# A change to a kernel

A Trainium2 kernel in raw Bass. Each change is traced through the code before it is run; then its result is given, and at the end why.

## The inputs

From the reference program:

~~~python
D_MODEL = 1024
BATCH = 1
SEQ = 256
DEPTH = 1
CTX_LEN = 256
GRID_W = 64
D_RNN = 1024
RNN_HEADS = 4
RNN_HEAD_DIM = D_RNN // RNN_HEADS
CONV_W = 4
LRU_C = 8.0
D_POOL = 1024
POOL_WINDOWS = (2, 4, 8, 16)
POOL_GROUP = D_POOL // len(POOL_WINDOWS)
IN_COLS = 2 * D_RNN + D_POOL + 2 * D_MODEL
N_EXPERTS = 32
TOP_K = 4
D_FF = 1024
SWIGLU_LIMIT = 7.0
SWIGLU_ALPHA = 1.702
EPS = 1e-6
kernel_name = 'hybrid_rglru_pool_moe_block'
_drawn_inputs = setup_inputs
def setup_inputs(seed: int = 0) -> dict:
    key = jax.random.key(seed)
    ks = iter(jax.random.split(key, 40))
    f32 = jnp.float32
    L = DEPTH
    def nrm(shape, scale):
        return jax.random.normal(next(ks), shape, f32) * scale
    def gain(shape):
        return 1.0 + 0.05 * jax.random.normal(next(ks), shape, f32)
    u = jax.random.uniform(next(ks), (L, 2, D_RNN), f32, minval=0.9, maxval=0.999)
    a0 = u ** (1.0 / LRU_C)
    lam = jnp.log(a0) - jnp.log1p(-a0)
    return {
        'x': nrm((BATCH, SEQ, D_MODEL), 1.0),
        'c': nrm((BATCH, D_MODEL), 1.0),
        'ctx': nrm((BATCH, CTX_LEN, D_MODEL), 1.0),
        'c_ctx': nrm((D_MODEL,), 1.0),
        'w_mod': nrm((L, D_MODEL, 6 * D_MODEL), 0.5 * D_MODEL ** -0.5),
        'b_mod': nrm((L, 6 * D_MODEL), 0.02),
        'norm_pre_mix': gain((L, D_MODEL)),
        'norm_post_mix': gain((L, D_MODEL)),
        'norm_pre_ffn': gain((L, D_MODEL)),
        'norm_post_ffn': gain((L, D_MODEL)),
        'w_in': nrm((L, D_MODEL, IN_COLS), D_MODEL ** -0.5),
        'conv_w': nrm((L, CONV_W, D_RNN), CONV_W ** -0.5),
        'conv_b': nrm((L, D_RNN), 0.02),
        'lru_wa': nrm((L, 2, RNN_HEADS, RNN_HEAD_DIM, RNN_HEAD_DIM), RNN_HEAD_DIM ** -0.5),
        'lru_ba': nrm((L, 2, D_RNN), 0.02),
        'lru_wx': nrm((L, 2, RNN_HEADS, RNN_HEAD_DIM, RNN_HEAD_DIM), RNN_HEAD_DIM ** -0.5),
        'lru_bx': nrm((L, 2, D_RNN), 0.02),
        'lru_lambda': lam,
        'pool_w': nrm((L, len(POOL_WINDOWS), POOL_GROUP, POOL_GROUP), POOL_GROUP ** -0.5),
        'pool_scale': 1.0 + 0.1 * jax.random.normal(next(ks), (L, D_POOL), f32),
        'w_rnn_proj': nrm((L, D_RNN, D_MODEL), D_RNN ** -0.5),
        'w_pool_proj': nrm((L, D_POOL, D_MODEL), D_POOL ** -0.5),
        'w_out': nrm((L, D_MODEL, D_MODEL), D_MODEL ** -0.5),
        'router_w': nrm((L, D_MODEL, N_EXPERTS), D_MODEL ** -0.5),
        'router_b': nrm((L, N_EXPERTS), 0.01),
        'exp_w1': nrm((L, N_EXPERTS, D_MODEL, 2 * D_FF), D_MODEL ** -0.5),
        'exp_b1': nrm((L, N_EXPERTS, 2 * D_FF), 0.02),
        'exp_w2': nrm((L, N_EXPERTS, D_FF, D_MODEL), D_FF ** -0.5),
        'exp_b2': nrm((L, N_EXPERTS, D_MODEL), 0.02),
    }
def setup_inputs(seed=0):
    import zlib
    import numpy as np
    out = dict(_drawn_inputs(seed))
    spreads = {}
    factors = {'norm_post_ffn': 4.13, 'lru_ba': 8.0, 'lru_bx': 8.0, 'exp_b1': 8.0, 'exp_b2': 8.0}
    for name, (base, spread) in spreads.items():
        noise = np.random.default_rng([zlib.crc32(name.encode()), seed]).standard_normal(out[name].shape)
        drawn = base * np.exp(spread * noise) if base else spread * noise
        out[name] = __import__('jax').numpy.asarray(drawn.astype(out[name].dtype))
    for name, factor in factors.items():
        out[name] = (out[name] * factor).astype(out[name].dtype)
    return out
~~~

## The kernel

This version passes the check below. Parts that the changes do not touch are left out, as marked.

~~~python
from contextlib import ExitStack
import numpy as np
import concourse.bass as bass
from concourse import mybir
F32 = mybir.dt.float32
BF16 = mybir.dt.bfloat16
I32 = mybir.dt.int32
U32 = mybir.dt.uint32
ALU = mybir.AluOpType
ACT = mybir.ActivationFunctionType
AX = mybir.AxisListType
ds = bass.ds
P = 128
D = 1024
KT = D // P
# ... lines 16 to 18 left out
TT = SEQ // P
# ... lines 20 to 22 left out
PAD = 8
PROW = ROW + 2 * PAD
CONV = 4
E = 32
# ... lines 27 to 33 stand in the diff
TWICE = 15
FOURS = [q for q in range(6, E - 2) if not TWICE <= q <= TWICE + 5]
NP = E + 1
FIXED = NP - 2
LAST = (E - 2) * CPI
ITEMS = NP + MORE
EPS = 1e-6
# ... lines 41 to 43 left out
CW = KT * CHUNK
BANK = 512
HALF = 512
# ... lines 47 to 68 left out
def front_plan():
    plan = [("xt", n, "V") for n in range(4)] + [("vec", 0, "V")] + [("xt", n, "A") for n in range(4, 8)]
    plan += [("xr", j, "A") for j in range(4)]
    for s in range(2 * HEADS):
        plan += [("lru", s, None), ("xr", s + 4, "A") if s < 4 else ("xp", s - 4, "A")]
    for kind in ("gg", "mr", "mp"):
        plan += [(kind, c, "A") for c in range(4)]
    plan += [("pw", g, "A") for g in range(4)]
    plan += [("rs", n, "A") for n in range(6)]
# ... lines 78 to 84 stand in the diff
    with ctx:
        def sb(name, shape, dt=F32):
            return ctx.enter_context(nc.sbuf_tensor(name, shape, dt))
        def sem(name):
            return ctx.enter_context(nc.semaphore(name))
        arena = sb("arena", [P, NSLOT * CW])
        def slot(n, w=CW):
            return arena[:, n * CW:n * CW + w]
        vtokb = sb("vtokb", [P, 2048])
        x1b = sb("x1b", [P, 2048])
        temps_at = -(-nc.sbuf_base // 32) * 32
        temps = sb("temps", [P, 4096])
        RB_at = -(-nc.sbuf_base // 32) * 32
        RB = sb("RB", [P, 1408])
        hot = sb("hot", [P, 512])
        b2buf = sb("b2buf", [P, D])
        g2row = sb("g2row", [P, D])
        psum = [ctx.enter_context(nc.psum_tensor(f"bank{b}", [P, BANK], F32)) for b in range(8)]
        ident = sb("ident", [P, P])
        ones = sb("ones", [P, P])
        upper = sb("upper", [P, P])
        slotno = sb("slotno", [P, 512])
        ecol = sb("ecol", [P, 96])
# ... lines 108 to 114 left out
        small = sb("small", [P, 160])
        lamw = sb("lamw", [P, 8 * 16])
        amod = sb("amod", [P, 2 * KT])
        stat = sb("stat", [P, 32])
# ... lines 119 to 122 left out
        rw = sb("rw", [P, KT * E])
        rb = sb("rb", [P, E])
        sh2T = sb("sh2T", [P, KT])
        tabE = sb("tabE", [1, ITEMS], I32)
        tabR = sb("tabR", [1, ITEMS], I32)
        more = sb("more", [1, 1], I32)
        rank = sb("rank", [P, TT * E])
        comb = sb("comb", [P, TT * E])
# ... lines 131 to 134 left out
        m2 = slot(M2)
        ypT = temps[:, 2048:4096].rearrange("p (j t) -> p j t", j=KT)
        mgT = m1.rearrange("p (j t) -> p j t", j=KT)
        hT = vtokb[:, :].rearrange("p (j t) -> p j t", j=KT)
        gT = x1b[:, :].rearrange("p (j t) -> p j t", j=KT)
        x1 = x1b[:, :].rearrange("p (t d) -> p t d", t=TT)
        vtok = vtokb[:, :].rearrange("p (t d) -> p t d", t=TT)
        mG = temps[:, 2048:4096].rearrange("p (t d) -> p t d", t=TT)
        vT = temps[:, 0:2048].rearrange("p (j t) -> p j t", j=KT)
        scratch = slot(M2, D)
        modrow = [temps[:, g * 256:(g + 1) * 256] for g in range(2)]
        modw = [slot(n).rearrange("p (k n) -> p k n", k=4) for n in MOD_SLOTS]
        iotaI = nc.alloc_sbuf_tensor_at("iotaI", [P, 512], I32, offset=RB_at)
        acc = [slot(ACC), slot(ACC + 1)]
        row = {"g1": slot(ROWS_AT, D), "sc2": arena[:, ROWS_AT * CW + D:(ROWS_AT + 1) * CW], "sh2": b2buf[:, :], "g2": g2row[:, :]}
        ACC_ROWS = [("g1", "sh2"), ("sc2", "g2")]
# ... lines 151 to 156 left out
        xrp = RB[:, 0:4 * CP].rearrange("p (b s t) -> p b s t", b=2, s=2)
# ... lines 158 to 162 left out
        brow = {g: arena[:, TMP * CW + n * D:TMP * CW + (n + 1) * D] for n, g in enumerate(("g1", "sh2", "sc2", "g2"))}
        nrow = {g: arena[:, TMP * CW + (n + 4) * D:TMP * CW + (n + 5) * D] for n, g in enumerate(("g1", "sc2", "g2"))}
        wpair = [arena[:, n * CW:(n + 2) * CW] for n in PAIRS]
        w1_at = [w.rearrange("p (r n) -> p r n", r=2) for w in wpair]
        w2_at = [w.rearrange("p (r n) -> p r n", r=4) for w in wpair]
        sh2rw = RB[:, 0:KT * E].rearrange("p (k e) -> p k e", k=KT)
# ... lines 169 to 179 stand in the diff
        inc = RB[0:MORE, 864:896]
        combT = RB[0:E, 896:1152]
        posr = RB[0:MORE, 1152:1248].rearrange("p (r e) -> p r e", r=3)
        exc = RB[0:MORE, 1248:1280]
        look = RB[0:MORE, 192:384].rearrange("p (q n) -> p q n", q=2)
        tabf = RB[0:MORE, 384:386]
        turn = RB[0:MORE, 448:480]
# ... lines 187 to 193 stand in the diff
        selw = hot[:, 0:256].rearrange("p (t c) -> p t c", t=TT)
        gt = hot[:, 256:512]
        sel = gt[:, 0:128].rearrange("p (t c) -> p t c", t=TT)
        xg = temps[:, 0:512].rearrange("p (h j c) -> p h j c", h=2, j=4)
        xgt = temps[:, 512:1024]
        glu, sg, lin, yS = (vtokb[:, q * HALF:(q + 1) * HALF] for q in range(4))
        actT = sg.rearrange("p (h j c) -> p h j c", h=2, j=4)
        actf = lin
        vpart = [nc.alloc_sbuf_tensor_at(f"vpart{n}", [P, 2 * D], BF16, offset=temps_at + at)[:, :].rearrange("p (t d) -> p t d", t=TT)
# ... lines 203 to 211 left out
        xres_landed, b2_landed = sem("xres_landed"), sem("b2_landed")
# ... lines 213 to 217 left out
        modrow_ready, coef_read, wo_landed, wo_done = (
            sem(n) for n in ("modrow_ready", "coef_read", "wo_landed", "wo_done"))
# ... lines 220 to 227 left out
        g2_part, g2_summed, g2_ready, y_half = (sem(n) for n in ("g2_part", "g2_summed", "g2_ready", "y_half"))
        sh2_turned, sh2_ready, rb_summed, w_ready, gather_half = (
            sem(n) for n in ("sh2_turned", "sh2_ready", "rb_summed", "w_ready", "gather_half"))
# ... lines 231 to 235 left out
        job_done = sem("job_done")
        read_act, read_dve = sem("read_act"), sem("read_dve")
# ... lines 238 to 245 left out
        ssq2_ready, var2, root2, x1_ready, v_ready, ssq3_ready, var3, root3 = (
            sem(n) for n in ("ssq2_ready", "var2", "root2", "x1_ready", "v_ready", "ssq3_ready", "var3", "root3"))
        neg_max, exps_ready, mask_ready, comb_ready = (
            sem(n) for n in ("neg_max", "exps_ready", "mask_ready", "comb_ready"))
        table_ready, table_done, items_ready = sem("table_ready"), sem("table_done"), sem("items_ready")
        sel_ready, selw_ready, gather_done = sem("sel_ready"), sem("selw_ready"), sem("gather_done")
        glu_ready, sig_ready, act_ready = sem("glu_ready"), sem("sig_ready"), sem("act_ready")
        spread_done, gt_ready, y_ready, scatter_done = (
# ... lines 254 to 259 stand in the diff
        read_at = []
        for kind, n, reader in plan:
            if kind == "lru":
                continue
            number[kind, n] = len(read_at)
# ... lines 265 to 267 left out
        TAIL_BANK = {("rk", 0): 6, ("vt", 2): 0, ("vt", 3): 1, ("lg", 1): 7, ("rk", 1): 6}
        BANK_AFTER = {("rk", 0): ("vt", 1), ("lg", 1): ("lg", 0), ("rk", 1): ("rk", 0)}
        def bank_of(kind, n):
            return psum[TAIL_BANK.get((kind, n), 4 + number[kind, n] % 4)]
        def read_of(kind, n):
            reader, count = read_at[number[kind, n]]
            return (read_act if reader == "A" else read_dve), count
# ... lines 275 to 359 left out
        def _(sp):
            def load_expert(q, e, c):
                s = (q * CPI + c) % WSLOTS
                sp.dma_start((w1_at if c < 4 else w2_at)[s], expert_src(e, c)).then_inc(expert_landed[s], 16)
            def load_by_four(q, e, c):
# ... lines 365 to 367 left out
                elif is_double(q, c):
                    to = arena[:, (PAIRS[s] - 2) * CW:(PAIRS[s] + 2) * CW].rearrange("p (r n) -> p r n", r=4)
                    sp.dma_start(to, four_rows(e, c)).then_inc(expert_landed[s], 16)
                else:
                    r = 2 * (1 - c % 2)
                    sp.dma_start(w1_at[s], four_rows(e, c)[:, r:r + 2, :]).then_inc(expert_landed[s], 16)
            def load_last(e, c):
# ... lines 375 to 380 left out
                sp.dma_start(to[:, 0:m, :], src[:, 0:m, :]).then_inc(tail_half[c], 16)
                if c == 5:
                    sp.dma_start(to[:, 2:3, :], src[:, 2:3, :]).then_inc(tail_third, 16)
                    m = 3
                sp.dma_start(to[:, m:, :], src[:, m:, :]).then_inc(expert_landed[s], 16)
            def load_refill(e, c):
                sp.wait_ge(half_used, 1)
                sp.dma_start(w1_at[0][:, 0:1, :], expert_src(e, c)[:, 0:1, :]).then_inc(half_landed, 16)
                sp.wait_ge(w_used, 1)
                sp.dma_start(w1_at[0][:, 1:2, :], expert_src(e, c)[:, 1:2, :]).then_inc(expert_landed[0], 16)
            def load_mod(g):
                for n in range(4):
                    r = slice(n * 256, (n + 1) * 256)
                    for w in range(2):
                        o = w * D + g * HALF
                        sp.dma_start(modw[2 * (2 * g + n // 2) + w][:, n % 2 * 2:n % 2 * 2 + 2, :],
                                     w_mod[r, o:o + HALF].rearrange("(k p) n -> p k n", p=P)).then_inc(mod_landed[4 * g + n], 16)
            for t in range(4):
                src = I["ctx" if t < 2 else "x"][0, t % 2 * P:(t % 2 + 1) * P, :]
                sp.dma_start(xin[:, t, :], src).then_inc(tokens_landed[t], 16)
            load_vectors(sp, (ROWS1 + ROWS2)[1::2])
            for n, parts in enumerate(chunks):
                if n < 2:
                    load_mod(n)
                if n >= RING:
                    sp.wait_ge(*chunk_used(n - RING))
                at = RING_SLOTS[n % RING] * CW
                for src, o in parts:
# ... lines 409 to 414 left out
                    sp.dma_start(dst, src).then_inc(ring_landed[n % RING], 16)
                if n == chunk_no["pp", 2]:
                    sp.wait_ge(job_done, number["mp", 3] + 1)
                    load_expert(0, 0, 0)
                if n == chunk_no["pp", 3]:
                    sp.wait_ge(job_done, number["pw", 3] + 1)
                    load_expert(0, 0, 1)
                if n == chunk_no["rp", 0]:
                    sp.wait_ge(job_done, number["rs", 5] + 1)
                    sp.wait_ge(g2_part, 1)
                    for c in range(4):
                        sp.dma_start(wo_w[c], I["w_out"][0, c * 256:(c + 1) * 256, :].rearrange(
                            "(k p) n -> p k n", p=P)).then_inc(wo_landed, 16)
            sp.wait_ge(rows_ready, 1)
            load_expert(0, 0, 2)
            load_expert(0, 0, 3)
            sp.wait_ge(*chunk_used(chunk_no["rp", 1]))
            sp.wait_ge(*chunk_used(chunk_no["rp", 2]))
            load_expert(1, 1, 0)
            sp.wait_ge(*chunk_used(chunk_no["rp", 3]))
            load_expert(1, 1, 1)
            sp.dma_start(x1, I["x"][0].rearrange("(t p) d -> p t d", p=P)).then_inc(xres_landed, 16)
            sp.wait_ge(wo_done, 2 * TT)
# ... lines 438 to 445 stand in the diff
                    sp.wait_ge(items_ready, 1)
                e = q if q < FETCHED else sp.value_load(tabE[0:1, q + (q > TWICE):q + (q > TWICE) + 1], min_val=0, max_val=E - 1)
                for c in range(CPI):
# ... lines 449 to 451 left out
                    if n > 0 and not (c and is_double(q, c - 1)):
                        n += int(is_double(q, c))
                        sp.wait_ge(w_used, place_done(n // CPI) * CPI + n % CPI + 1)
# ... lines 455 to 460 left out
            last_item = sp.value_load(more[0:1, 0:1], min_val=0, max_val=MORE - 1) + (NP - 1)
            with sp.Fori(NP - 1, last_item + 1) as i:
                e = sp.value_load(tabE[0:1, ds(i, 1)], min_val=0, max_val=E - 1)
                for c in range(CPI):
                    sp.wait_ge(w_used, (i - 1) * CPI + (c + 1))
                    load_last(e, c)
            for t in range(TT):
                for half in range(2):
                    r = slice(half * HALF, (half + 1) * HALF)
                    sp.wait_ge(out_ready, 2 * t + half + 1)
                    sp.dma_start(out[0, t * P:(t + 1) * P, r], x1[:, t, r]).then_inc(out_written, 16)
            sp.wait_ge(out_written, 16 * 2 * TT)
        @block.gpsimd
        def _(pool):
            g = nc.gpsimd
            chain = [0]
            def link(ins):
                chain[0] += 1
                ins.then_inc(pool_chain, 1)
                pool.wait_ge(pool_chain, chain[0])
# ... lines 481 to 491 left out
            g.tensor_tensor(unit[:, :], unit[:, :], ident[:, 3 * E:4 * E], ALU.add).then_inc(unit_ready, 1)
# ... lines 493 to 506 left out
            for n in range(16):
# ... lines 508 to 510 left out
                if n >= GM_EARLY:
                    pool.wait_ge(job_done, number["gg", 0] + 1 + (n - GM_EARLY))
# ... lines 513 to 515 left out
            for g_row, c in (("g1", 2), ("sh2", 3), ("sc2", 4), ("g2", 5)):
                pool.dma_start(brow[g_row], xrows(I["b_mod"][0:1, c * D:(c + 1) * D])).then_inc(brow_landed, 16)
# ... lines 518 to 528 left out
            def bias_rows_of(e):
                g.tensor_copy(bsel[:, :], unit[:, ds(e, 1)].broadcast_to([P, SLOTS])).then_inc(bsel_ready, 1)
# ... lines 531 to 546 left out
        def _(pe):
            mm = nc.tensor.matmul
            job = [0]
            def start_job(kind, n):
                m = job[0]
                if (kind, n) in TAIL_BANK:
                    if (kind, n) in BANK_AFTER:
                        pe.wait_ge(*read_of(*BANK_AFTER[kind, n]))
                    else:
                        pe.wait_ge(v_ready, 1)
                    return bank_of(kind, n)
                if m >= 4:
                    reader, count = read_at[m - 4]
                    pe.wait_ge(read_act if reader == "A" else read_dve, count)
                return psum[4 + m % 4]
            def end_job(ins):
                job[0] += 1
                ins.then_inc(job_done, 1)
# ... lines 565 to 568 left out
            def wo(t, h, k0=0, k1=KT):
                for k in range(k0, k1):
                    last = mm(psum[2 * t + h][:, :], mgT[:, k, t * P:(t + 1) * P],
                              wo_w[k // 2][:, k % 2, h * HALF:(h + 1) * HALF], start=(k == 0), stop=(k == KT - 1))
                if k1 == KT:
                    last.then_inc(wo_done, 1)
            def fill(b, n, w=BANK):
# ... lines 576 to 584 stand in the diff
                pe.wait_ge(*read_of("vt", 0))
                bank_read(4)
                bias_products()
            def bias_products():
                for q in range(4):
                    h = q % 2
                    mm(psum[4 + q // 2][h * SLOTS:(h + 1) * SLOTS, :], bsel[:, :], b1p[:, q * HALF:(q + 1) * HALF],
                       start=True, stop=False)
            def bank_read(b):
                pe.wait_ge(*read_of(*max((key for key in number if bank_of(*key) is psum[b]), key=lambda key: number[key])))
            def mod_columns(g):
                for k in range(KT):
                    n = 2 * g + k // 4
                    if g == 0 and k == 6:
                        pe.wait_ge(consts_ready, 2)
                        fill(psum[3], 1, 256)
# ... lines 601 to 618 left out
            for kind, n, _ in plan:
# ... lines 620 to 682 left out
                elif kind in ("xp", "gg", "mr", "mp", "rp", "pp"):
                    if kind == "rp" and n == 0:
                        pe.wait_ge(yrnn_ready, 1)
                    if kind == "rp" and n == 3:
                        pe.wait_ge(gates_read, 2 * HEADS)
                        pe.wait_ge(sh2_ready, 1)
                        mm(psum[3][:, 0:E], ones[:, :], sh2sum, start=True, stop=True).then_inc(rb_summed, 1)
                    if kind == "pp" and n == 0:
                        pe.wait_ge(read_act, read_at[number["pw", 3]][1])
# ... lines 692 to 708 left out
                elif kind == "rs":
                    pe.wait_ge(gm_done, 16)
                    end_job(mm(b[:, :], ones[:, :], acc[n // 4][:, n % 4 * HALF:(n % 4 + 1) * HALF], start=True, stop=True))
                elif kind == "vt":
                    t, q = n // 2, n % 2
                    if n == 0:
# ... lines 715 to 719 left out
                        wo(0, 0, 6, KT)
                        wo(0, 1)
                        wo(1, 0)
                        pe.wait_ge(rb_summed, 2)
# ... lines 724 to 736 stand in the diff
                        wo(1, 1, 2, 6)
                        pe.wait_ge(late_landed, 16 * 2)
                    for k in range(KT):
                        if k % 4 == 0:
                            pe.wait_ge(*read_of("vt", 2 * n + k // 4))
                        last = mm(b[:, 0:E], vT[:, k, n * P:(n + 1) * P], rw[:, k * E:(k + 1) * E],
                                  start=(k == 0), stop=(k == KT - 1))
                    end_job(last)
                elif kind == "rk" and n == 0:
                    wo(1, 1, 6, KT)
# ... lines 747 to 753 stand in the diff
                    end_job(mm(b[:, 0:E], upper[:, :], mask[:, 1, :], start=False, stop=True))
                    pe.wait_ge(g2_ready, 2)
                    mm(psum[2][:, 0:E], ones[:, :], mask[:, 0, :], start=True, stop=False)
                    mm(psum[2][:, 0:E], ones[:, :], mask[:, 1, :], start=False, stop=True).then_inc(cnt_done, 1)
            def turn_weights():
                pe.wait_ge(comb_ready, 1)
                pe.wait_ge(*read_of("vt", 2))
                for t in range(TT):
# ... lines 762 to 768 stand in the diff
                    if q:
# ... lines 770 to 775 stand in the diff
            def first_turn(q):
                pe.wait_ge(xgt_ready, q + 1)
                if q:
                    bank_read(7)
                for j in range(2 * q, 2 * q + 2):
                    last = nc.tensor.transpose(psum[1 + 6 * q][:, j * P:(j + 1) * P], xgt[:, q * 256 + j % 2:q * 256 + 256:2], ident[:, :])
# ... lines 782 to 934 left out
            pe.wait_ge(*read_of("vt", 3))
# ... lines 936 to 946 left out
        def _(act):
# ... lines 948 to 950 left out
            def link(ins):
                chain[0] += 1
                ins.then_inc(act_chain, 1)
                act.wait_ge(act_chain, chain[0])
            def job_of(kind, n):
                act.wait_ge(job_done, number[kind, n] + 1)
                return bank_of(kind, n)
            act.wait_ge(consts_ready, 1)
            a.activation(small[:, 100:102], ones[:, 0:2], ACT.Sqrt)
            for t in range(4):
                act.wait_ge(tokens_landed[t], 16)
                a.activation(temps[:, 2048:3072], xin[:, t, :], ACT.Square, accum_out=stat[:, t:t + 1]).then_inc(ssq_ready, 1)
                act.wait_ge(ssq_ready, t + 1)
                if t % 2:
                    act.wait_ge(rstd_var, t // 2 + 1)
                    a.activation(stat[:, 7 + t:9 + t], stat[:, 3 + t:5 + t], ACT.Sqrt).then_inc(rstd_root, 1)
            a.activation(small[:, 102:104], ones[:, 0:2], ACT.Tanh)
            act.wait_ge(*read_of("vec", 0))
            a.activation(small[:, 0:16], vecT[:, 0:16], ACT.Tanh, scale=0.5).then_inc(silu_th, 1)
            for n in range(4, 8):
                b = job_of("xt", n)
                t, q = n // 2, n % 2
                a.activation(uT[:, 4 * q:4 * q + 4, t * P:(t + 1) * P], b[:, :].rearrange("p (j t) -> p j t", j=4),
                             ACT.Copy).then_inc(read_act, 1)
            act.wait_ge(lam_abs, 1)
            a.activation(lamw[:, 16:32], lamw[:, 0:16], ACT.Exp, scale=-1.0).then_inc(lam_exp, 1)
            for g in range(2):
                act.wait_ge(mod_ready, g + 1)
                act.wait_ge(read_act, read_at[number["xt", 7]][1])
                act.wait_ge(read_dve, read_at[number["xt", 3]][1])
# ... lines 981 to 989 left out
            act.dma_start(rb[:, :], I["router_b"].broadcast_to([P, E])).then_inc(late_landed, 16)
            act.wait_ge(consts_ready, 2)
            def take_xr(j):
# ... lines 993 to 995 left out
                a.activation(xrp[:, j % 2, :, 2:2 + CTX], b[:, :].rearrange("p (s t) -> p s t", s=2),
                             ACT.Copy).then_inc(read_act, 1)
# ... lines 998 to 1000 left out
            for s in range(2 * HEADS):
# ... lines 1002 to 1021 left out
                else:
# ... lines 1023 to 1027 left out
                    ins.then_inc(read_act, 1)
            for c in range(4):
                b = job_of("gg", c)
                a.activation(x1b[:, c * 512:(c + 1) * 512], b[:, :], ACT.Copy).then_inc(read_act, 1)
            act.wait_ge(read_act, read_at[number["gg", 3]][1])
            a.activation(x1b[:, :], x1b[:, :], ACT.Gelu_apprx_tanh).then_inc(gelu_ready, 1)
            for kind, dst in (("mr", m1), ("mp", m2)):
                if kind == "mp":
                    act.wait_ge(gm_done, GM_EARLY)
                for c in range(4):
                    b = job_of(kind, c)
                    a.activation(dst[:, c * 512:(c + 1) * 512], b[:, :], ACT.Tanh, scale=0.5).then_inc(read_act, 1)
            for gi in range(4):
                b = job_of("pw", gi)
                for j in range(2):
                    c = COL["pool_scale"] + 2 * gi + j
                    ins = a.activation(ypT[:, 2 * gi + j, :], b[:, j * SEQ:(j + 1) * SEQ], ACT.Copy,
                                       scale=vecT[:, c:c + 1])
                ins.then_inc(read_act, 1)
            for n in range(6):
                b = job_of("rs", n)
                r = row[ACC_ROWS[n // 4][n % 4 // 2]]
                a.activation(r[:, n % 2 * HALF:(n % 2 + 1) * HALF], b[:, :], ACT.Copy).then_inc(read_act, 1)
            a.activation(stat[:, 16:18], ones[:, 0:2], ACT.Sqrt).then_inc(act_warm, 1)
            act.wait_ge(act_warm, 1)
            act.wait_ge(rows_ready, 1)
            for kk in range(KT):
                act.dma_start(sh2T[:, kk:kk + 1], row["sh2"][0:1, kk * P:(kk + 1) * P]).then_inc(sh2_turned, 16)
            act.wait_ge(merged_ready, 4)
            def square_mix(t, h):
                act.wait_ge(wo_done, 2 * t + h + 1)
# ... lines 1059 to 1094 stand in the diff
                    act.wait_ge(gather_half, q + 1)
                    a.activation(xgt[:, r], psum[3 - q][:, r], ACT.Copy).then_inc(xgt_ready, 1)
                for q in range(2):
                    act.wait_ge(xT_done, q + 1)
                    a.activation(xg[:, :, 2 * q:2 * q + 2, :], psum[1 + 6 * q][:, q * 256:(q + 1) * 256].rearrange(
                        "p (j h c) -> p h j c", j=2, h=2), ACT.Copy).then_inc(xg_ready, 1)
            def take_tokens(n):
                act.wait_ge(gather_done, n)
                b = psum[6]
                a.activation(xgt, b[:, :], ACT.Copy).then_inc(xgt_ready, 1)
                act.wait_ge(xT_done, n + 2)
                b = psum[4]
                a.activation(xg, b[:, :].rearrange("p (j h c) -> p h j c", j=4, h=2), ACT.Copy).then_inc(xg_ready, 1)
            def item(i, last=False):
# ... lines 1109 to 1113 left out
                a.activation(gt, psum[5][:, 0:SEQ], ACT.Copy).then_inc(gt_ready, 1)
                if last:
                    a.activation(small[:, 40:42], ones[:, 0:2], ACT.Sqrt).then_inc(act_warm, 1)
                    for q in range(2):
                        act.wait_ge(y_half, q + 1)
                        a.activation(yS[:, q * 256:(q + 1) * 256], psum[6 + q][:, 0:256], ACT.Copy).then_inc(y_ready, 1)
                    return
                act.wait_ge(w_used, i * CPI + CPI)
# ... lines 1122 to 1128 stand in the diff
                a.activation(vpart[1][:, t, :], vtok[:, t, :], ACT.Copy).then_inc(mid_ready, 1)
            for i in range(FIXED):
                item(i)
            act.wait_ge(items_ready, 1)
# ... lines 1133 to 1136 left out
            def square_out(t, half):
# ... lines 1138 to 1141 left out
                a.activation(glu, psum[2 * t + half][:, :], ACT.Square,
                             accum_out=small[:, 32 + n:33 + n]).then_inc(ssq4_ready, 1)
                act.wait_ge(ssq4_ready, 2 * t + (1 if half else 2))
            def root_out(t):
                act.wait_ge(var4, t + 1)
                a.activation(small[:, 40 + t:41 + t], small[:, 38 + t:39 + t], ACT.Sqrt).then_inc(root4, 1)
# ... lines 1148 to 1155 left out
        def _(dve):
            v = nc.vector
            chain = [0]
            def link(ins):
                chain[0] += 1
                ins.then_inc(dve_chain, 1)
                dve.wait_ge(dve_chain, chain[0])
            def job_of(kind, n):
                dve.wait_ge(job_done, number[kind, n] + 1)
                return bank_of(kind, n)
            def col(name, n=0, w=1):
                return vecT[:, COL[name] + n:COL[name] + n + w]
            def take_turned(n):
                t, q = n // 2, n % 2
                b = job_of("xt", n)
                v.tensor_copy(uT[:, 4 * q:4 * q + 4, t * P:(t + 1) * P], b[:, :].rearrange("p (j t) -> p j t", j=4)).then_inc(read_dve, 1)
            for h in range(2):
                dve.wait_ge(ssq_ready, 2 * h + 2)
                v.tensor_scalar(stat[:, 4 + 2 * h:6 + 2 * h], stat[:, 2 * h:2 * h + 2], 1.0 / D, EPS, ALU.mult, ALU.add).then_inc(rstd_var, 1)
                dve.wait_ge(rstd_root, h + 1)
                link(v.reciprocal(stat[:, 8 + 2 * h:10 + 2 * h], stat[:, 8 + 2 * h:10 + 2 * h]))
                for t in range(2 * h, 2 * h + 2):
                    v.tensor_scalar(xin[:, t, :], xin[:, t, :], stat[:, 8 + t:9 + t], None, ALU.mult).then_inc(tok_scaled, 1)
# ... lines 1179 to 1183 left out
            v.tensor_copy(vecT[:, :], b[:, 0:NVEC]).then_inc(read_dve, 1)
# ... lines 1185 to 1196 left out
            def take_mod(g):
# ... lines 1198 to 1209 left out
                dve.wait_ge(read_act, read_at[number["xt", 7]][1])
                dve.wait_ge(read_dve, read_at[number["xt", 3]][1])
# ... lines 1212 to 1236 left out
            def conv(j):
                dve.wait_ge(read_act, read_at[number["xr", j]][1])
# ... lines 1239 to 1302 left out
            for gi in range(4):
                dve.wait_ge(read_act, read_at[number["xp", gi]][1])
# ... lines 1305 to 1328 left out
            v.tensor_tensor(g2row[:, :], acc[1][:, D:2 * D], nrow["g2"], ALU.mult)
            link(v.tensor_tensor(brow["g2"][0:1, :], brow["g2"][0:1, :], nrow["g2"][0:1, :], ALU.mult))
            v.tensor_tensor(g2row[0:1, :], g2row[0:1, :], brow["g2"][0:1, :], ALU.add).then_inc(g2_part, 1)
            dve.wait_ge(read_act, read_at[number["rs", 5]][1])
            for g in ("g1", "sh2", "sc2"):
                ins = v.tensor_tensor(row[g], row[g], brow[g], ALU.add)
            link(ins)
            v.scalar_tensor_tensor(row["g1"], row["g1"], 0.5, nrow["g1"], ALU.mult, ALU.mult)
            v.scalar_tensor_tensor(row["sc2"], row["sc2"], 1.0, nrow["sc2"], ALU.add, ALU.mult).then_inc(rows_ready, 1)
            dve.wait_ge(rows_ready, 1)
            for c in range(4):
                r = slice(c * 512, (c + 1) * 512)
                if c == 0:
                    dve.wait_ge(read_act, read_at[number["mp", 3]][1])
                b = job_of("pp", c)
                v.scalar_tensor_tensor(m2[:, r], m2[:, r], 1.0, b[:, :], ALU.add, ALU.mult).then_inc(read_dve, 1)
            dve.wait_ge(sh2_turned, 16 * KT)
            dve.wait_ge(late_landed, 16 * 2)
            sh = sh2T[:, :].rearrange("p (k e) -> p k e", e=1).broadcast_to([P, KT, E])
            link(v.tensor_tensor(sh2rw, rw[:, :].rearrange("p (k e) -> p k e", k=KT), sh, ALU.mult))
            v.tensor_reduce(sh2sum, sh2rw.rearrange("p k e -> p e k"), AX.X, ALU.add).then_inc(sh2_ready, 1)
            for c in range(4):
                r = slice(c * 512, (c + 1) * 512)
                b = job_of("rp", c)
                v.scalar_tensor_tensor(m1[:, r], m1[:, r], 1.0, b[:, :], ALU.add, ALU.mult).then_inc(read_dve, 1)
                dve.wait_ge(read_dve, read_at[number["rp", c]][1])
# ... lines 1355 to 1357 left out
            def one_hot(e, r, to=selp):
                for t in range(TT):
                    ins = v.tensor_scalar(to[:, t, :], slotno[:, ds(r * 128, SLOTS)], rank[:, ds(e + t * E, 1)], None,
                                          ALU.is_equal)
                ins.then_inc(sel_ready, 1)
            def weighted(e, r):
                for t in range(TT):
# ... lines 1365 to 1402 stand in the diff
                v.scalar_tensor_tensor(lg[:, t, :], b[:, 0:E], stat[:, 26 + t:27 + t], rb[:, :],
# ... lines 1404 to 1414 stand in the diff
                dve.wait_ge(mask_ready, t + 1)
                ins = v.scalar_tensor_tensor(rank_v[:, t, :], b[:, 0:E], 1.0, mask[:, t, :], ALU.add, ALU.mult)
# ... lines 1417 to 1442 stand in the diff
            for r in range(3):
                ins = v.tensor_scalar(ovr[:, r, :], cnt, float(SLOTS * (r + 1)), None, ALU.is_gt)
            link(ins)
            num = ecol[0:MORE, 0:E]
            link(v.tensor_tensor(turn, ovr[:, 0, :], num, ALU.mult))
            link(v.tensor_reduce(pick, turn, AX.X, ALU.max))
# ... lines 1449 to 1451 left out
            link(v.scalar_tensor_tensor(ovr[:, 0, :], num, pick, ovr[:, 0, :], ALU.not_equal, ALU.mult))
            v.tensor_scalar(turn, num, pick, back, ALU.is_equal, ALU.mult)
            v.tensor_scalar(same, num, pick, None, ALU.is_equal)
            link(v.tensor_scalar(place, num, float(TWICE), away, ALU.is_equal, ALU.mult))
# ... lines 1456 to 1469 left out
            v.tensor_reduce(tabf, look, AX.X, ALU.add).then_inc(table_ready, 1)
# ... lines 1471 to 1476 left out
            for t in range(TT):
                dve.wait_ge(high_ready, t + 1)
                v.tensor_tensor(vtok[:, t, :], vtok[:, t, :], vpart[0][:, t, :], ALU.subtract).then_inc(rest_ready, 1)
            for t in range(TT):
                dve.wait_ge(mid_ready, t + 1)
                v.tensor_tensor(vpart[2][:, t, :], vtok[:, t, :], vpart[1][:, t, :], ALU.subtract).then_inc(low_ready, 1)
# ... lines 1483 to 1537 left out
            def variance(t):
                dve.wait_ge(ssq4_ready, 2 * t + 2)
                then(v.tensor_tensor(small[:, 36 + t:37 + t], small[:, 32 + t:33 + t], small[:, 34 + t:35 + t], ALU.add))
                v.tensor_scalar(small[:, 38 + t:39 + t], small[:, 36 + t:37 + t], 1.0 / D, EPS, ALU.mult, ALU.add).then_inc(var4, 1)
# ... lines 1542 to 1548 left out
            dve.wait_ge(g2_ready, 2)
# ... lines 1550 to 1575 left out
~~~

## The check

Each version is built for the chip and then run in the instruction-level simulator with its race detector on. The run must end, and the outputs must be finite and agree with the reference within bounds. A version can fail by a data race, a semaphore race, a deadlock, NaN or inf, wrong values, a read of memory that it has not written, or a refusal by the build. The simulator fills memory that was never written with NaN and refuses most reads of bytes that still belong to an earlier tile. The race detector takes semaphore waits and drains, with what follows from them, as order. Queue order serves between TensorE's matmuls and transposes, except in the row-tile case below; on another engine it does not order a compute instruction's write after an earlier compute instruction's read, whatever the distance. It also counts as data races, when nothing orders them, two engines on one PSUM bank and 32-partition quadrant, reads included; two matmuls from different row tiles of one tiling mode into one bank and quadrant; and two Pool instructions in which different Q7 cores both read or both write the same 16 partitions, the cores being counted from each operand's start partition. A wait on an engine's compute instruction covers its earlier compute instructions. Most reads of SBUF or PSUM bytes last written under another tensor's name are refused, padding included.

## Change 1, to the kernel above

~~~diff
--- before.py
+++ after.py
@@ -27,7 +27,7 @@
 TOPK = 4
 SLOTS = 64
 MORE = 16
-FILL = (3, 1, 2)
+NEVER = 3.0e38
 CPI = 6
 SECOND_BIAS = 9
 FETCHED = 2
@@ -78,7 +78,7 @@
     plan += [("pp", c, "V") for c in range(4)]
     plan += [("rp", c, "V") for c in range(4)]
     for t in range(TT):
-        plan += [("vt", 2 * t, "A"), ("vt", 2 * t + 1, "A"), ("lg", t, "V"), ("rk", t, "V")]
+        plan += [("vt", 2 * t, "A"), ("vt", 2 * t + 1, "V" if t else "A"), ("lg", t, "V"), ("rk", t, "V")]
     return plan
 def build(nc, I, out):
     ctx = ExitStack()
@@ -169,11 +169,10 @@
         sh2sum = RB[:, KT * E:KT * E + E]
         lg = RB[:, 0:64].rearrange("p (t e) -> p t e", t=TT)
         mx = RB[:, 64:80].rearrange("p (t k) -> p t k", t=TT)
-        ixf = RB[:, 80:96].rearrange("p (t k) -> p t k", t=TT)
         ew = RB[:, 96:104].rearrange("p (t k) -> p t k", t=TT)
         mask = RB[:, 128:192].rearrange("p (t e) -> p t e", t=TT)
-        oh = RB[:, 192:448].rearrange("p (t k e) -> p t k e", t=TT, k=TOPK)
-        ohw = RB[:, 448:704].rearrange("p (t k e) -> p t k e", t=TT, k=TOPK)
+        lgr = RB[:, 192:256].rearrange("p (t e) -> p t e", t=TT)
+        ex = RB[:, 256:320].rearrange("p (t e) -> p t e", t=TT)
         cnt = RB[0:MORE, 704:736]
         ovr = RB[0:MORE, 736:832].rearrange("p (r e) -> p r e", r=3)
         ovs = RB[0:MORE, 832:864]
@@ -187,7 +186,6 @@
         place = RB[0:MORE, 480:512]
         same = RB[0:MORE, 544:576]
         pick, away, back = (RB[0:MORE, 512 + n:513 + n] for n in range(3))
-        ixu = sb("ixu", [P, 16], U32)
         b2s = b2buf[0:E, :]
         rank_v = rank[:, :].rearrange("p (t e) -> p t e", t=TT)
         comb_v = comb[:, :].rearrange("p (t e) -> p t e", t=TT)
@@ -254,6 +252,7 @@
             sem(n) for n in ("spread_done", "gt_ready", "y_ready", "scatter_done"))
         ssq4_ready, var4, root4, out_ready = sem("ssq4_ready"), sem("var4"), sem("root4"), sem("out_ready")
         act_warm = sem("act_warm")
+        left_read = sem("left_read")
         act_chain, dve_chain, pool_chain, tail_chain = sem("act_chain"), sem("dve_chain"), sem("pool_chain"), sem("tail_chain")
         plan = front_plan()
         number, reads = {}, {"A": 0, "V": 0}
@@ -438,8 +437,9 @@
             load_expert(1, 1, 2)
             load_expert(0, 0, 4)
             sp.wait_ge(ssq3_ready, 2 * TT)
-            sp.wait_ge(v_ready, TT)
+            sp.wait_ge(x1_ready, 2 * TT)
             load_expert(0, 0, 5)
+            sp.wait_ge(v_ready, TT + 1)
             sp.dma_start(b2s, I["exp_b2"][0]).then_inc(b2_landed, 16)
             for q in range(1, E - 1):
                 if q == FETCHED:
@@ -576,9 +576,14 @@
                 for _ in range(n):
                     mm(b[:, 0:w], ones[:, :], slotno[:, 0:w], start=True, stop=True)
             def sum_g2(h):
-                pe.wait_ge(x1_ready, 3)
+                if h:
+                    pe.wait_ge(ssq2_ready, 2 * TT)
+                    pe.wait_ge(w_ready, 3)
+                else:
+                    pe.wait_ge(ssq2_ready, 3)
+                    pe.wait_ge(left_read, 1)
                 pe.wait_ge(g2_part, 1)
-                mm(psum[3 - h][:, :], ones[:, :], g2row[:, h * HALF:(h + 1) * HALF], start=True, stop=True).then_inc(g2_summed, 1)
+                mm(psum[2 + h][:, :], ones[:, :], g2row[:, h * HALF:(h + 1) * HALF], start=True, stop=True).then_inc(g2_summed, 1)
             def first_bias():
                 pe.wait_ge(b1_ready, 1)
                 pe.wait_ge(bsel_ready, 1)
@@ -724,13 +729,12 @@
                         wo(1, 1, 0, 2)
                     if n == 2:
                         first_bias()
-                        fill(psum[0], FILL[0])
-                    if n == 3:
                         sum_g2(0)
+                        fill(psum[0], 1, 256)
                     pe.wait_ge(w_ready, 2 * t + q + 1)
                     for j in range(4):
                         k = 4 * q + j
-                        last = nc.tensor.transpose(b[:, j * P:(j + 1) * P], mG[:, t, k * P:(k + 1) * P], ident[:, :])
+                        last = nc.tensor.transpose(b[:, j * P:(j + 1) * P], mG[:, 0, k * P:(k + 1) * P], ident[:, :])
                     end_job(last)
                 elif kind == "lg":
                     if n == 0:
@@ -747,7 +751,6 @@
                     pe.wait_ge(mask_ready, 1)
                     end_job(mm(b[:, 0:E], upper[:, :], mask[:, 0, :], start=True, stop=True))
                 elif kind == "rk":
-                    fill(b, FILL[2] - 1)
                     sum_g2(1)
                     mm(b[:, 0:E], ones[:, :], mask[:, 0, :], start=True, stop=False)
                     pe.wait_ge(mask_ready, 2)
@@ -762,7 +765,7 @@
                     last = nc.tensor.transpose(psum[0][0:E, t * P:(t + 1) * P], comb_v[:, t, :], ident[:, :])
                 last.then_inc(ct_done, 1)
             def first_gather():
-                pe.wait_ge(v_ready, TT)
+                pe.wait_ge(v_ready, 1)
                 pe.wait_ge(sel_ready, 1)
                 for q in range(2):
                     r = slice(q * 256, (q + 1) * 256)
@@ -770,6 +773,8 @@
                         pe.wait_ge(cnt_read, 1)
                     for t in range(TT):
                         for h in range(2):
+                            if t and not q:
+                                pe.wait_ge(v_ready, t + h + 1)
                             last = mm(psum[3 - q][h * SLOTS:(h + 1) * SLOTS, r], sel[:, t, :],
                                       vtok[:, t, h * HALF + q * 256:h * HALF + (q + 1) * 256], start=(t == 0), stop=(t == TT - 1))
                     last.then_inc(gather_half, 1)
@@ -1059,36 +1064,39 @@
                 a.activation(scratch[:, h * HALF:(h + 1) * HALF], psum[2 * t + h][:, :], ACT.Square, scale=0.5,
                              accum_out=small[:, 64 + 2 * t + h:65 + 2 * t + h]).then_inc(ssq2_ready, 1)
                 act.wait_ge(ssq2_ready, 2 * t + h + 1)
+            def take_turned(n):
+                t, q = n // 2, n % 2
+                b = job_of("vt", n)
+                a.activation(vT[:, 4 * q:4 * q + 4, t * P:(t + 1) * P], b[:, :].rearrange("p (j t) -> p j t", j=4),
+                             ACT.Copy).then_inc(read_act, 1)
             def roots(t):
                 act.wait_ge(var2, t + 1)
                 a.activation(stat[:, 16 + t:17 + t], stat[:, 14 + t:15 + t], ACT.Sqrt).then_inc(root2, 1)
-                for h in range(2):
-                    n = 2 * t + h
-                    act.wait_ge(x1_ready, n + 1)
+                if t:
+                    take_turned(2)
+                for n in (2 * t + t, 2 * t + 1 - t):
+                    h = n % 2
+                    act.wait_ge(x1_ready, 2 * t + (h != t) + 1)
                     a.activation(scratch[:, h * HALF:(h + 1) * HALF], x1[:, t, h * HALF:(h + 1) * HALF], ACT.Square,
                                  accum_out=small[:, 68 + n:69 + n]).then_inc(ssq3_ready, 1)
-                    act.wait_ge(ssq3_ready, n + 1)
+                    act.wait_ge(ssq3_ready, 2 * t + (h != t) + 1)
                 act.wait_ge(var3, t + 1)
                 a.activation(stat[:, 24 + t:25 + t], stat[:, 22 + t:23 + t], ACT.Sqrt).then_inc(root3, 1)
-            def take_turned(t):
-                for q in range(2):
-                    b = job_of("vt", 2 * t + q)
-                    a.activation(vT[:, 4 * q:4 * q + 4, t * P:(t + 1) * P], b[:, :].rearrange("p (j t) -> p j t", j=4),
-                                 ACT.Copy).then_inc(read_act, 1)
             square_mix(0, 0)
             square_mix(0, 1)
             roots(0)
             square_mix(1, 0)
             take_turned(0)
+            take_turned(1)
             square_mix(1, 1)
             roots(1)
-            take_turned(1)
             for t in range(TT):
                 act.wait_ge(g2_summed, t + 1)
-                a.activation(g2row[:, t * HALF:(t + 1) * HALF], psum[3 - t][:, :], ACT.Copy).then_inc(g2_ready, 1)
+                a.activation(g2row[:, t * HALF:(t + 1) * HALF], psum[2 + t][:, :], ACT.Copy).then_inc(g2_ready, 1)
                 act.wait_ge(neg_max, t + 1)
                 a.activation(ew[:, t, :], mx[:, t, 0:TOPK], ACT.Exp, bias=stat[:, 28 + t:29 + t],
-                             accum_out=stat[:, 30 + t:31 + t]).then_inc(exps_ready, 1)
+                             accum_out=stat[:, 30 + t:31 + t])
+                a.activation(ex[:, t, :], lg[:, t, :], ACT.Exp, bias=stat[:, 28 + t:29 + t]).then_inc(exps_ready, 1)
             def take_first():
                 for q in range(2):
                     r = slice(q * 256, (q + 1) * 256)
@@ -1122,7 +1130,7 @@
                 a.activation(yS, psum[6][:, :], ACT.Copy).then_inc(y_ready, 1)
             take_first()
             for t in range(TT):
-                act.wait_ge(v_ready, t + 1)
+                act.wait_ge(v_ready, 2 * t + 1)
                 a.activation(vpart[0][:, t, :], vtok[:, t, :], ACT.Copy).then_inc(high_ready, 1)
             for t in range(TT):
                 act.wait_ge(rest_ready, t + 1)
@@ -1365,38 +1373,68 @@
                     ins = v.tensor_scalar(selw[:, t, :], slotno[:, ds(r * 128, 128)], rank[:, ds(e + t * E, 1)],
                                           comb[:, ds(e + t * E, 1)], ALU.is_equal, ALU.mult)
                 ins.then_inc(selw_ready, 1)
-            ib = ecol[:, 0:E].rearrange("p (k e) -> p k e", k=1).broadcast_to([P, TOPK, E])
             def mix_half(t, h):
                 dve.wait_ge(ssq2_ready, 2 * t + h + 1)
                 r = slice(h * HALF, (h + 1) * HALF)
                 return v.tensor_tensor(mG[:, t, r], psum[2 * t + h][:, :], row["g1"][:, r], ALU.mult)
-            def tokens_of(t):
+            def root_of_mix(t):
                 dve.wait_ge(ssq2_ready, 2 * t + 2)
                 link(v.tensor_tensor(stat[:, 12 + t:13 + t], small[:, 64 + 2 * t:65 + 2 * t], small[:, 65 + 2 * t:66 + 2 * t], ALU.add))
                 v.tensor_scalar(stat[:, 14 + t:15 + t], stat[:, 12 + t:13 + t], 1.0 / D, EPS, ALU.mult, ALU.add).then_inc(var2, 1)
                 link(mix_half(t, 1))
                 dve.wait_ge(root2, t + 1)
                 link(v.reciprocal(stat[:, 18 + t:19 + t], stat[:, 16 + t:17 + t]))
+            def residual(t, h):
                 dve.wait_ge(xres_landed, 16)
+                r = slice(h * HALF, (h + 1) * HALF)
+                v.scalar_tensor_tensor(x1[:, t, r], mG[:, t, r], stat[:, 18 + t:19 + t], x1[:, t, r],
+                                       ALU.mult, ALU.add).then_inc(x1_ready, 1)
+            def variance_of_sum(t):
+                dve.wait_ge(ssq3_ready, 2 * t + 2)
+                s0, s1 = (small[:, 68 + 2 * t + q:69 + 2 * t + q] for q in range(2))
+                link(v.tensor_tensor(stat[:, 20 + t:21 + t], s0, s1, ALU.add))
+                v.tensor_scalar(stat[:, 22 + t:23 + t], stat[:, 20 + t:21 + t], 1.0 / D, EPS, ALU.mult, ALU.add).then_inc(var3, 1)
+            def root_of_sum(t):
+                dve.wait_ge(root3, t + 1)
+                link(v.reciprocal(stat[:, 26 + t:27 + t], stat[:, 24 + t:25 + t]))
+            def first_tokens():
+                root_of_mix(0)
+                residual(0, 0)
+                residual(0, 1)
                 for h in range(2):
                     r = slice(h * HALF, (h + 1) * HALF)
-                    v.scalar_tensor_tensor(x1[:, t, r], mG[:, t, r], stat[:, 18 + t:19 + t], x1[:, t, r],
-                                           ALU.mult, ALU.add).then_inc(x1_ready, 1)
-                for h in range(2):
-                    r = slice(h * HALF, (h + 1) * HALF)
-                    dve.wait_ge(x1_ready, 2 * t + h + 1)
+                    dve.wait_ge(x1_ready, h + 1)
                     if h:
-                        dve.wait_ge(ssq3_ready, 2 * t + 2)
-                        s0, s1 = (small[:, 68 + 2 * t + q:69 + 2 * t + q] for q in range(2))
-                        link(v.tensor_tensor(stat[:, 20 + t:21 + t], s0, s1, ALU.add))
-                        v.tensor_scalar(stat[:, 22 + t:23 + t], stat[:, 20 + t:21 + t], 1.0 / D, EPS, ALU.mult, ALU.add).then_inc(var3, 1)
-                    v.tensor_tensor(mG[:, t, r], x1[:, t, r], row["sc2"][:, r], ALU.mult).then_inc(w_ready, 1)
-                dve.wait_ge(root3, t + 1)
-                link(v.reciprocal(stat[:, 26 + t:27 + t], stat[:, 24 + t:25 + t]))
-                dve.wait_ge(w_ready, 2 * t + 2)
+                        variance_of_sum(0)
+                    v.tensor_tensor(mG[:, 0, r], x1[:, 0, r], row["sc2"][:, r], ALU.mult).then_inc(w_ready, 1)
+                root_of_sum(0)
+                dve.wait_ge(w_ready, 2)
                 dve.wait_ge(b1_ready, 1)
-                v.scalar_tensor_tensor(vtok[:, t, :], mG[:, t, :], stat[:, 26 + t:27 + t], row["sh2"],
-                                       ALU.mult, ALU.add).then_inc(v_ready, 1)
+                v.scalar_tensor_tensor(vtok[:, 0, :], mG[:, 0, :], stat[:, 26:27], row["sh2"], ALU.mult, ALU.add).then_inc(v_ready, 1)
+            def scaled_parts():
+                mix_half(1, 0).then_inc(left_read, 1)
+                dve.wait_ge(left_read, 1)
+                dve.wait_ge(job_done, number["vt", 1] + 1)
+                v.tensor_tensor(mG[:, 0, 0:HALF], mG[:, 1, 0:HALF], row["sc2"][:, 0:HALF], ALU.mult)
+                dve.wait_ge(xres_landed, 16)
+                v.tensor_tensor(vtok[:, 1, 0:HALF], x1[:, 1, 0:HALF], row["sc2"][:, 0:HALF], ALU.mult)
+            def second_tokens():
+                root_of_mix(1)
+                v.scalar_tensor_tensor(mG[:, 0, 0:HALF], mG[:, 0, 0:HALF], stat[:, 19:20], vtok[:, 1, 0:HALF],
+                                       ALU.mult, ALU.add).then_inc(w_ready, 1)
+                residual(1, 1)
+                dve.wait_ge(x1_ready, 3)
+                v.tensor_tensor(mG[:, 0, HALF:D], x1[:, 1, HALF:D], row["sc2"][:, HALF:D], ALU.mult).then_inc(w_ready, 1)
+                residual(1, 0)
+                take_rank(0)
+                b = job_of("vt", 3)
+                v.tensor_copy(vT[:, 4:8, P:2 * P], b[:, :].rearrange("p (j t) -> p j t", j=4)).then_inc(read_dve, 1)
+                variance_of_sum(1)
+                root_of_sum(1)
+            def second_values(h):
+                dve.wait_ge(w_ready, 2 * TT)
+                r = slice(h * HALF, (h + 1) * HALF)
+                v.scalar_tensor_tensor(vtok[:, 1, r], mG[:, 0, r], stat[:, 27:28], row["sh2"][:, r], ALU.mult, ALU.add).then_inc(v_ready, 1)
             def route(t):
                 b = job_of("lg", t)
                 dve.wait_ge(rb_summed, 2)
@@ -1404,11 +1442,10 @@
                                        ALU.mult, ALU.add).then_inc(read_dve, 1)
                 dve.wait_ge(read_dve, read_at[number["lg", t]][1])
                 link(v.max(mx[:, t, :], lg[:, t, :]))
-                link(v.max_index(ixu[:, 8 * t:8 * t + 8], mx[:, t, :], lg[:, t, :]))
-                link(v.tensor_copy(ixf[:, t, :], ixu[:, 8 * t:8 * t + 8]))
-                xb = ixf[:, t, 0:TOPK].rearrange("p (k e) -> p k e", e=1).broadcast_to([P, TOPK, E])
-                link(v.tensor_tensor(oh[:, t], ib, xb, ALU.is_equal))
-                v.tensor_reduce(mask[:, t, :], oh[:, t].rearrange("p k e -> p e k"), AX.X, ALU.add).then_inc(mask_ready, 1)
+                link(v.memset(mx[:, t, TOPK:8], NEVER))
+                link(v.match_replace(lgr[:, t, :], mx[:, t, :], lg[:, t, :], NEVER))
+                v.tensor_tensor(mask[:, t, :], lgr[:, t, :], lg[:, t, :], ALU.not_equal).then_inc(mask_ready, 1)
+            def largest(t):
                 v.tensor_scalar(stat[:, 28 + t:29 + t], mx[:, t, 0:1], -1.0, None, ALU.mult).then_inc(neg_max, 1)
             def take_rank(t):
                 b = job_of("rk", t)
@@ -1417,26 +1454,24 @@
                 ins.then_inc(read_dve, 1)
                 dve.wait_ge(*((read_dve, read_at[number["rk", t]][1])))
             mix_half(0, 0)
-            tokens_of(0)
-            mix_half(1, 0)
+            first_tokens()
+            scaled_parts()
             route(0)
-            tokens_of(1)
-            take_rank(0)
+            largest(0)
+            second_tokens()
             route(1)
+            second_values(0)
             take_rank(1)
             one_hot(0, 0, to=sel)
+            second_values(1)
+            largest(1)
             dve.wait_ge(cnt_done, 1)
             v.tensor_copy(cnt, psum[2][0:MORE, 0:E]).then_inc(cnt_read, 1)
             dve.wait_ge(exps_ready, TT)
             link(v.reciprocal(small[:, 48:50], stat[:, 30:32]))
             for t in range(TT):
-                ins = v.tensor_scalar(ew[:, t, :], ew[:, t, :], small[:, 48 + t:49 + t], None, ALU.mult)
-            link(ins)
-            for t in range(TT):
-                wb = ew[:, t, :].rearrange("p (k e) -> p k e", e=1).broadcast_to([P, TOPK, E])
-                ins = v.tensor_tensor(ohw[:, t], oh[:, t], wb, ALU.mult)
-            link(ins)
-            v.tensor_reduce(comb_v, ohw.rearrange("p t k e -> p t e k"), AX.X, ALU.add).then_inc(comb_ready, 1)
+                ins = v.scalar_tensor_tensor(comb_v[:, t, :], ex[:, t, :], small[:, 48 + t:49 + t], mask[:, t, :], ALU.mult, ALU.mult)
+            ins.then_inc(comb_ready, 1)
             dve.wait_ge(comb_ready, 1)
             weighted(0, 0)
             dve.wait_ge(cnt_read, 1)
~~~

### Trace

1. Hunks.
- `FILL` goes, `NEVER = 3.0e38` comes.
- Plan: job ("vt", 3) changes reader from "A" to "V"; `read_act`, `read_dve` counts shift.
- RB: `ixf`, `oh`, `ohw` removed; `lgr` = RB[:,192:256], `ex` = RB[:,256:320].
- `ixu` removed; semaphore `left_read` added.
- SP: `load_expert(0, 0, 5)` waits `x1_ready` 4; the `b2s` DMA waits `v_ready` 3.
- `sum_g2`: bank 2+h, new waits.
- "vt": `sum_g2(0)` at n == 2, fill of psum[0], transposes read `mG[:, 0]`.
- "rk" 1: fill removed.
- `first_gather`: staged `v_ready` waits.
- ACT: `take_turned(n)` per job, square order swapped for t = 1, g2 read from psum[2+t], new Exp into `ex`.
- ACT `vpart[0]` waits `v_ready` 2t+1.
- DVE: `tokens_of` split; the mask comes from `memset` + `match_replace` + `not_equal`; `comb_v` from `ex`.

2. Semaphore counts. `v_ready`: `first_tokens` 1, `second_values(0)` 2, `second_values(1)` 3. SP waits 3 before overwriting `b2buf` (`row["sh2"]`), whose last DVE reader gives count 3. `first_gather`, q = 0, t = 1: h = 0 waits 2 (vtok[:,1,0:256]), h = 1 waits 3 (vtok[:,1,512:768]). ACT waits 1 and 3. `x1_ready`: 1, 2, then residual(1,1) = 3, residual(1,0) = 4. `roots(1)` takes n = 3 (h = 1, wait 3), then n = 2 (h = 0, wait 4); `ssq3_ready` 3, 4. All match, and each semaphore has one incrementing engine.

3. SP's weaker wait. Does `load_expert(0,0,5)` overwrite a slot still read? `row["sc2"]` and `row["g1"]` are last read by the `w_ready` 4 product, issued before residual(1,0), so `x1_ready` 4 covers them. `scratch` is covered by `ssq3_ready` 4. `PAIRS` is left out, so the slot itself cannot be named.

4. psum[2]. wo(1,0) writes; ACT `square_mix(1,0)` gives `ssq2_ready` 3; `mix_half(1,0)` waits 3 and gives `left_read`. `sum_g2(0)` waits both. ACT reads at `g2_summed` 1; the count matmul waits `g2_ready` 2. Ordered.

5. psum[3]. `sum_g2(1)` waits `ssq2_ready` 4 and `w_ready` 3; the `w_ready` 3 instruction follows `link(mix_half(1, 1))`. `first_gather` q = 0 comes after PE's `g2_ready` 2 wait. Closed.

6. psum[0] fill at n == 2: `start_job` waits `v_ready` 1, which follows DVE's `mix_half(0,0)` and its `ssq2_ready` 2 wait. ("vt",3) in psum[1] is read by DVE alone; `first_turn` q = 0 follows `sel_ready`-gated work, and the copy precedes `one_hot` on DVE.

7. Deadlock? PE order: vt0, vt1, lg0, rk0, vt2, vt3, lg1, rk1. `left_read` needs wo(1,0), issued in vt0. `scaled_parts` waits vt1, `route(0)` lg0. `root_of_mix(1)` needs `ssq2_ready` 4, from wo(1,1) in rk0. ACT: root2 = 2, then `take_turned(2)` waits vt2, which needs `w_ready` 3; DVE gives it after root2 = 2 and `first_bias` needs only ACT's earlier read of vt0. vt3 needs `w_ready` 4, given before `take_rank(0)`. `variance_of_sum(1)` needs `ssq3_ready` 4, free once vt2 ends. lg1 needs both reads. ACT's g2 loop comes after `roots(1)`; t = 1 waits `neg_max` 2, given by `largest(1)` after `take_rank(1)`, which needs rk1; rk1's `end_job` precedes its `g2_ready` 2 wait, and `g2_ready` 2 is posted before the `neg_max` 2 wait. No cycle.

8. DVE neighbours in `scaled_parts`. `mG[:,1,0:HALF]` is read after `wait_ge(left_read, 1)`. `mG[:,0,0:HALF]` is written after `job_done` for vt1 (PE readers of both halves). Its earlier DVE reader is the `v_ready` 1 instruction; `left_read` sits on a later DVE instruction and covers it. vtok[:,1,0:HALF] overlays `hT`, whose readers, in left-out lines, likely end long before vt1. Both results are consumed in `second_tokens`, after the links in `route(0)`.

9. `second_tokens`. The `w_ready` 3 instruction reads stat[:,19], linked. residual(1,1) reads `mG[:,1,HALF:]`, linked. residual(1,0) writes x1[:,1,0:HALF], read in `scaled_parts` before several links: closed. `mG[:,0,HALF:D]` readers were covered in step 8. The vT[:,4:8,128:256] write in temps[0:2048] is disjoint from ACT's blocks; lg0 reads only columns 0:128 of each row. `second_values(0)` overwrites vtok[:,1,0:HALF], read by `w_ready` 3, after waiting 4.

10. Values. Half 0 of token tile 1: (mG·sc2)·r + x·sc2 = (mG·r + x)·sc2, with x read before the residual update. Transposes of vt2 read k = 0..3 and vt3 k = 4..7 of `mG[:,0]`. `comb_v` = exp(lg − max)·(1/Σ top four)·mask equals the old weights.

11. Routing. `mx` holds the eight largest; slots 4..7 become 3e38, which no logit equals. `match_replace` replaces the four matches with 3e38, and `not_equal` marks them. Is four repeated, unmatched 3e38 accepted, and is the operand order (out, values to match, stream, constant) right? The Trainium skill does not say; it names only the load-and-replace pair. This stays open. `memset` follows a linked `max`; `largest` reads mx[:,t,0].

12. RB overlaps. `lgr[:,0]` = 192:224 overlaps `sh2rw` (0:256), read by the reduce that posts `sh2_ready`; the later `read_dve` wait covers it. `ex[:,0]` = 256:288 overlaps `sh2sum`, read by PE's `rb_summed` matmul; ACT waited `wo_done`, on later PE work. `look` (192:384) is written later by DVE, after `comb_ready`, which covers the reads of `lgr` and `ex`. All are views of `RB`.

13. ACT neighbours. The `ew` Exp has lost its increment; `exps_ready` on the following Exp covers it and stat[:,30+t]. `ex` reads `lg`, covered by `neg_max`. Both Exps read the same bias and write different bytes. The two `comb_v` writes are disjoint; `mask[:,1]` was waited in `take_rank(1)`. Removing `link`s there drops nothing: the reciprocal is still linked.

14. `mx` versus lg RB: `largest(0)` reads mx[:,0,0] while `route(1)` writes mx[:,1]: disjoint. `small[:,48:50]` unchanged. Removed `FILL` has no remaining printed use; `FILL[1]` would lie in left-out lines, if anywhere.

15. Weighing. No certain fault was found. The riskiest new access is the overwrite of `mG[:,0,0:HALF]`, closed by `dve.wait_ge(job_done, number["vt", 1] + 1)` with the `left_read` wait. Remaining doubts are the slot of the earlier expert load and the builder's handling of `match_replace`. The forecast is a pass.

Verdict before the run: it passes the check (chance of passing: 66 in 100).

### Result

The version passed the check. It also gave the right result on a Trainium2 chip.

## Why change 1 passed

A near version failed with a data race:

~~~text
PsumBankConflict: PSUM bank conflict (core 0): Activation READ(bank3) and the earlier DVE READ(bank3) both use PSUM bank 3, partitions 0-31, and nothing orders them: the earlier instruction is DVE instruction #266 and engine Activation is only synchronized with DVE instructions through #254.
Prior Instruction I-7336 : DVE TensorTensor wait:S[wo_done]>=4 out=[dt.float32@temps_set+2560:[[4096, 128], [1, 512]]] in=[dt.float32@bank3_set:[[512, 128], [1, 512]], dt.float32@hot_set:[[512, 128], [1, 512]]] op=AluOpType.mult 
[cut]
~~~

From that version to this one (the hunks that bear on the fault; 4 others are left out):

~~~diff
--- before.py
+++ after.py
@@ -140,5 +140,4 @@
         x1 = x1b[:, :].rearrange("p (t d) -> p t d", t=TT)
         vtok = vtokb[:, :].rearrange("p (t d) -> p t d", t=TT)
-        g1sc2 = hot[:, :]
         mG = temps[:, 2048:4096].rearrange("p (t d) -> p t d", t=TT)
         vT = temps[:, 0:2048].rearrange("p (j t) -> p j t", j=KT)
@@ -1420,13 +1418,13 @@
                 v.tensor_tensor(mG[:, 0, 0:HALF], mG[:, 1, 0:HALF], row["sc2"][:, 0:HALF], ALU.mult)
                 dve.wait_ge(xres_landed, 16)
-                v.tensor_tensor(vtok[:, 1, :], x1[:, 1, :], row["sc2"], ALU.mult)
+                v.tensor_tensor(vtok[:, 1, 0:HALF], x1[:, 1, 0:HALF], row["sc2"][:, 0:HALF], ALU.mult)
             def second_tokens():
-                dve.wait_ge(wo_done, 2 * TT)
-                v.tensor_tensor(mG[:, 0, HALF:D], psum[3][:, :], g1sc2, ALU.mult)
                 root_of_mix(1)
-                for h in range(2):
-                    r = slice(h * HALF, (h + 1) * HALF)
-                    v.scalar_tensor_tensor(mG[:, 0, r], mG[:, 0, r], stat[:, 19:20], vtok[:, 1, r], ALU.mult, ALU.add).then_inc(w_ready, 1)
-                residual(1)
+                v.scalar_tensor_tensor(mG[:, 0, 0:HALF], mG[:, 0, 0:HALF], stat[:, 19:20], vtok[:, 1, 0:HALF],
+                                       ALU.mult, ALU.add).then_inc(w_ready, 1)
+                residual(1, 1)
+                dve.wait_ge(x1_ready, 3)
+                v.tensor_tensor(mG[:, 0, HALF:D], x1[:, 1, HALF:D], row["sc2"][:, HALF:D], ALU.mult).then_inc(w_ready, 1)
+                residual(1, 0)
                 take_rank(0)
                 b = job_of("vt", 3)
~~~

The place most exposed is psum[3] after `wo(1, 1)`, which both ScalarE and VectorE read. The deciding rule comes from the check's list and from the Trainium skill, "PSUM — Partial Sum Buffer". Two engines must not use one bank and 32-partition quadrant at once, reads included; on trn2 this raises `PSUM_COLLISION`, and colliding readers mostly get wrong data.

In the passing version VectorE reads that product through `mix_half(1, 1)`, behind `dve.wait_ge(ssq2_ready, 2 * t + h + 1)`, which is count 4. The Square in `square_mix(1, 1)` posts that count, so ScalarE's read has completed.

The near version added an earlier read in `second_tokens`: `v.tensor_tensor(mG[:, 0, HALF:D], psum[3][:, :], g1sc2, ALU.mult)`, behind `dve.wait_ge(wo_done, 2 * TT)` alone. That is I-7336: wait `wo_done>=4`, output `temps_set+2560` (2048 + 512), second input `hot_set` (`g1sc2 = hot[:, :]`). The message does not print the Activation instruction. It is likely `square_mix(1, 1)`, which also waits for `wo_done` 4, so one increment releases both readers.

The passing version drops that read. It forms `mG[:, 0, HALF:D]` from `x1[:, 1, HALF:D]` in SBUF, after `dve.wait_ge(x1_ready, 3)`.

The trace in hindsight. The forecast was right, but step 15 did not name the place where the near version failed. Step 4 ordered the two readers of psum[2]. Step 5 checked only TensorE's writes to psum[3] and never named the `ssq2_ready` 4 wait before `mix_half(1, 1)`.

Step 3, "`row["g1"]` are last read by the `w_ready` 4 product": `mix_half(1, 1)` reads `row["g1"]` last; `x1_ready` 4 still covers it.

Step 6, "`mix_half(0,0)` and its `ssq2_ready` 2 wait": `mix_half(0, 0)` waits for count 1, and the wait for count 2 is in `root_of_mix(0)`; `v_ready` 1 follows both.

Step 7, "`first_bias` needs only ACT's earlier read of vt0": it also waits `b1_ready` 1, `bsel_ready` 1 and `bank_read(4)`.

Step 3 (`PAIRS`) and step 8 (readers of `hT`) rested on left-out lines. The pass and the chip result settle step 11's `match_replace` doubt for these inputs; the race detector's pass settles the expert slot for the check.

To carry over. When a change reorders or adds a VectorE read of a PSUM bank that ScalarE also reads, check that one reader waits for the other to complete, directly on its semaphore or through another engine that has waited for it. Both waiting on the matmul's semaphore leaves them unordered on the bank.
